# A change to a kernel

A Trainium2 kernel in raw Bass. Each change is traced through the code before it is run; then its result is given, and at the end why.

## The inputs

From the reference program:

~~~python
D_MODEL = 1024
BATCH = 1
SEQ = 256
DEPTH = 2
CHUNK = 64
D_MIX = D_MODEL
GM_WIDTH = D_MIX // 2
GM_HEADS = 8
GM_HEAD_DIM = GM_WIDTH // GM_HEADS
GM_BLOCK = 128
SB_WIDTH = D_MIX - GM_WIDTH
SB_HEADS = 8
SB_HEAD_DIM = SB_WIDTH // SB_HEADS
SB_BLOCK = 128
IN_COLS = 2 * GM_WIDTH + 3 * SB_WIDTH
PEER_HEADS = 8
PEER_QUERY_DIM = 256
PEER_HALF = PEER_QUERY_DIM // 2
N_KEYS = 128
N_EXPERTS = N_KEYS * N_KEYS
PEER_TOPK = 16
PEER_BLOCK = 128
ADA_SCALE = 0.5
EPS = 1e-6
N_EVEN = (DEPTH + 1) // 2
N_ODD = DEPTH // 2
D_FF = 2816
FFN_RES = 0.5
NORM_EPS = 1e-6
POOL_WINDOWS = (2, 4, 8, 16)
N_POOL_GROUPS = 4
POOL_WIDTH = D_MODEL // 2
POOL_GROUP = POOL_WIDTH // N_POOL_GROUPS
CONV_WIDTH = D_MODEL // 2
CONV_KERNEL = 31
AB_IN = POOL_WIDTH + 2 * CONV_WIDTH
AB_OUT = POOL_WIDTH + CONV_WIDTH
N_HEADS = 16
HEAD_DIM = 64
ATTN_WIDTH = N_HEADS * HEAD_DIM
N_IDX_HEADS = 8
IDX_DIM = 64
TOPK_MAX = 256
Q_BLOCK = 128
C_IN = sum(C_SPLITS)
REL_BUCKETS = 32
REL_MAX_DIST = 128
def setup_inputs(seed=0):
    out = dict(first_inputs(seed))
    for name, value in second_inputs(seed + 1).items():
        if name != "x":
            out[name + "_2"] = value
    for name, value in third_inputs(seed + 2).items():
        if name != "x":
            out[name + "_3"] = value
    return out
def setup_inputs(seed=0):
    import zlib
    import numpy as np
    out = dict(_drawn_inputs(seed))
    spreads = {}
    factors = {'d_skip_3': 2.758}
    for name, (base, spread) in spreads.items():
        noise = np.random.default_rng([zlib.crc32(name.encode()), seed]).standard_normal(out[name].shape)
        drawn = base * np.exp(spread * noise) if base else spread * noise
        out[name] = __import__('jax').numpy.asarray(drawn.astype(out[name].dtype))
    for name, factor in factors.items():
        out[name] = (out[name] * factor).astype(out[name].dtype)
    return out
~~~

## The kernel

This version passes the check below. Parts that the changes do not touch are left out, as marked.

~~~python
from collections import namedtuple
from contextlib import ExitStack, contextmanager
import math
import numpy as np
import concourse.bass as bass
from concourse import mybir
ALU = mybir.AluOpType
ACT = mybir.ActivationFunctionType
AX = mybir.AxisListType
F32 = mybir.dt.float32
F32R = mybir.dt.float32r
I32 = mybir.dt.int32
U32 = mybir.dt.uint32
P = 128
D = 1024
KT = D // P
SEQ = 256
NB = SEQ // P
HALF = D // 2
RING = 6
SLOT = 2048
BANK = 512
DFF = 2816
FF_COLS = 256
FF_STEPS = DFF // FF_COLS
EPS = 1e-6
# ... lines 27 to 31 left out
SIDE_RING = 6
SIDE_COLS = 1024
SIDE_GROUP = 2
# ... lines 35 to 47 left out
SSM_H = SSM_G * SSM_R
SSM_P = 64
def shape_constants():
    i = np.arange(P)
    eye = np.eye(P)
    before = i[:, None] < i[None, :]
    upto = i[:, None] <= i[None, :]
    strict3 = np.concatenate([before, np.ones((P, P)), before], 1)
    count = np.minimum(np.arange(SEQ)[None] + 1, np.array([2, 4, 8, 16])[:, None])
# ... lines 57 to 64 left out
    parts = {
# ... lines 66 to 75 left out
        "neghalf": np.full((P, 32), -0.5),
        "invcount": np.tile((1.0 / count[:, :16]).reshape(1, -1), (P, 1)),
# ... lines 78 to 80 left out
    for name, a in parts.items():
        where[name] = (at, at + a.shape[1])
        at += a.shape[1]
    return np.concatenate([np.asarray(a, np.float32) for a in parts.values()], 1), where
PARAM_GROUPS = [
    [("norm_mix", 16), ("norm_ffn", 16)],
    [("conv_w_3", 128)],
# ... lines 88 to 94 stand in the diff
    def __init__(self, nc, a):
        self.nc, self.a = nc, a
        self.ctx = ExitStack()
        self.n_stage = 0
    def sb(self, name, shape, dt=F32, ctx=None):
        if ctx is not None:
            name = f"{name}_{self.n_stage}"
        return (ctx or self.ctx).enter_context(self.nc.sbuf_tensor(name, shape, dt))
    def place(self):
        nc = self.nc
        consts, where = shape_constants()
        self.X = self.sb("X", [P, NB, D])
        self.hT = self.sb("hT", [P, KT, SEQ])
        self.ring = self.sb("ring", [P, RING, SLOT])
        self.cst = self.sb("cst", [P, consts.shape[1]])
# ... lines 110 to 112 left out
        self.ident = table("ident")
        self.anti = table("anti")
        self.upto = table("upto")
        self.after = table("after")
# ... lines 117 to 122 left out
        self.neghalf = table("neghalf")
        self.invcount = table("invcount")
        self.onehot = table("onehot")
        self.prm = self.sb("prm", [P, len(PARAM_GROUPS), P])
        self.ms = self.sb("ms", [P, NB])
        self.rstd = self.sb("rstd", [P, NB])
        self.mu = self.sb("mu", [P, NB])
        self.negmu = self.sb("negmu", [P, NB])
        self.xn = self.sb("xn", [P, NB, D])
        self.cact = self.sb("cact", [P, KT])
        self.first_mod = self.sb("first_mod", [P, 2 * KT])
        self.mod = self.sb("mod", [P, 48])
        self.modA = self.sb("modA", [P, 2, KT])
        self.gate = self.sb("gate", [P, 2, D])
        self.PS = self.ctx.enter_context(nc.psum_tensor("PS", [P, 8, BANK], F32))
        self.banks = [[nc.alloc_semaphore(f"stage{b}_{i}") for i in range(24)] for b in range(2)]
        self.w_landed = [nc.alloc_semaphore(f"w_landed{i}") for i in range(RING)]
        self.w_used = nc.alloc_semaphore("w_used")
        self.side_landed = [nc.alloc_semaphore(f"ada_landed{i}") for i in range(SIDE_RING)]
        self.side_used = nc.alloc_semaphore("ada_used")
        self.u_landed = [nc.alloc_semaphore(f"u_landed{i}") for i in range(URING)]
        self.v_landed = [nc.alloc_semaphore(f"v_landed{i}") for i in range(VRING)]
        self.u_used = nc.alloc_semaphore("u_used")
        self.v_used = nc.alloc_semaphore("v_used")
        self.gain_landed = nc.alloc_semaphore("gain_landed")
        self.gains = 0
    def col(self, name, j=0):
        for g, rows in enumerate(PARAM_GROUPS):
            at = 0
            for n, count in rows:
                if n == name:
                    return self.prm[:, g, at + j:at + count]
                at += count
        raise KeyError(name)
    def plan(self):
        a = self.a
        def lin(w, jobs):
            out = []
            for cols in jobs:
                cols = [cols] if isinstance(cols, tuple) else cols
                width = sum(n for _, n in cols)
                for g in range(w.shape[0] // 512):
                    rows = w[g * 512:(g + 1) * 512, :].rearrange("(k p) n -> p k n", p=P)
# ... lines 166 to 198 left out
        stages += [("ffn1_3", ffn(a["ffn1_w_gate_3"], a["ffn1_w_up_3"], a["ffn1_w_down_3"])),
                   ("ssm_in", lin(w3, [(6144, 32)] + [(2048 + c, 512) for c in range(0, 4096, 512)])),
                   ("ssm_z", lin(w3, full(2048) + [(6176 + c, 512) for c in range(0, 3072, 512)])),
                   ("ssm_out", lin(a["w_ssm_out_3"], full(D))),
                   ("att_out", lin(w3, [(9248 + c, 512) for c in range(0, 2048, 512)]) + lin(a["w_att_out_3"], full(D))),
                   ("mix3_out", lin(a["w_o_3"], full(D))),
# ... lines 205 to 209 left out
        self.landed_at, total = [], [0] * RING
        for n, chunk in enumerate(self.chunks):
            total[n % RING] += 16 * (len(chunk[1]) if chunk[0] == "lin" else 1)
            self.landed_at.append(total[n % RING])
        self.issued = self.taken = 0
    def load_weights(self, sp, name, side=None, hold=None, ahead=RING):
        end = self.chunk_end.get(name, self.taken)
        last = min(len(self.chunks), end + ahead)
        side_last = min(self.side_end, self.side_taken + side + SIDE_RING) if side is not None else self.side_issued
        side_first, first = self.side_issued, self.issued
        for n in range(first, last):
            due = side_last if name == "ahead" else side_first + -(-(side_last - side_first) * 3 * (n - first + 1) // (2 * (last - first)))
            self.load_side(sp, min(due, side_last))
            if hold and n == end:
                sp.wait_ge(*hold)
            if n >= RING:
                sp.wait_ge(self.w_used, n - RING + 1)
            slot = self.ring[:, n % RING, :]
            kind, what = self.chunks[n]
            if kind == "lin":
                for at, w, width, src in what:
                    dst = slot[:, 0:4 * width].rearrange("p (k n) -> p k n", k=4)[:, :, at:at + w]
                    sp.dma_start(dst, src).then_inc(self.w_landed[n % RING], 16)
            else:
                dst = slot.rearrange("p (k n) -> p k n", k=2)
                sp.dma_start(dst, what).then_inc(self.w_landed[n % RING], 16)
        self.load_side(sp, side_last)
        self.issued = max(first, last)
    def plan_side(self):
        order = [(0, 0), (0, 1), (0, 2), (1, 0), (1, 1), (1, 2)]
        self.side_chunks = [(l, g, k, h) for l, g in order for k in range(KT) for h in range(SIDE_GROUP)]
        self.side_issued = self.side_taken = self.side_end = 0
    def load_side(self, sp, upto):
        for n in range(self.side_issued, upto):
            if n >= SIDE_RING:
                sp.wait_ge(self.side_used, n - SIDE_RING + 1)
            l, g, k, h = self.side_chunks[n]
            c = (SIDE_GROUP * g + h) * SIDE_COLS
            sp.dma_start(self.side_ring[:, n % SIDE_RING, :],
                         self.a["ada_w"][l, k * P:(k + 1) * P, c:c + SIDE_COLS]).then_inc(self.side_landed[n % SIDE_RING], 16)
        self.side_issued = max(self.side_issued, upto)
    def sum_side(self, ve, count):
        for n in range(self.side_taken, self.side_taken + count):
            l, g, k, h = self.side_chunks[n]
            ve.wait_ge(self.side_landed[n % SIDE_RING], 16 * (n // SIDE_RING + 1))
            slot, acc, c = self.side_ring[:, n % SIDE_RING, :], self.side_acc[:, SIDE_GROUP * g + h, :], self.cact[:, k:k + 1]
            if k == 0:
                self.nc.vector.tensor_scalar(acc, slot, c, None, ALU.mult).then_inc(self.side_used, 1)
            else:
                self.nc.vector.scalar_tensor_tensor(acc, slot, c, acc, ALU.mult, ALU.add).then_inc(self.side_used, 1)
            if h == SIDE_GROUP - 1:
                self.nc.vector.drain()
        self.side_taken += count
    def sum_columns(self, out, v):
        for k in range(KT):
            ins = self.nc.tensor.matmul(out[:, k:k + 1], self.side_acc[:, v, k * P:(k + 1) * P], self.ones[:, 0:1],
                                        start=True, stop=True, skip_group_check=True)
        return ins
# ... lines 268 to 282 left out
    def stage(self, names, weights=None, side=None, hold=None, ahead=RING):
# ... lines 284 to 291 left out
            def _(pool):
                nc.gpsimd.sem_clear(range(other[0].num, other[-1].num + 1))
            if weights or side is not None:
                @block.sync
                def _(sp):
                    self.load_weights(sp, weights, side, hold, 2 if hold else ahead)
            yield block, namedtuple("StageSemaphores", names)(*mine[:len(names)])
    def norm_vector(self, ve, S, scale, shift, between=None):
        nc = self.nc
        for b in range(NB):
            nc.vector.tensor_tensor_reduce(self.xn[:, b, :], self.X[:, b, :], self.X[:, b, :], 1.0 / D, EPS,
                                           ALU.mult, ALU.add, self.ms[:, b:b + 1])
        nc.vector.drain().then_inc(S.n_ms, 1)
        if between:
            between()
        ve.wait_ge(S.n_rstd, 1)
        for b in range(NB):
            nc.vector.tensor_scalar(self.xn[:, b, :], self.X[:, b, :], self.rstd[:, b:b + 1], None,
                                    ALU.mult).then_inc(S.n_xn, 1)
        self.evacuate_tiles(ve, nc.vector, S, 1, scale, shift)
    def norm_gpsimd(self, pool, S):
        pool.wait_ge(S.n_ms, 1)
        self.nc.gpsimd.tensor_tensor(self.rstd[:], self.ms[:], self.neghalf[:, 0:NB], ALU.pow).then_inc(S.n_rstd, 1)
    def keep_clock(self, bank, count):
        for _ in range(count):
            self.nc.tensor.matmul(self.PS[:, bank, 0:P], self.ones, self.ident, start=True, stop=True, skip_group_check=True)
    def norm_tensor(self, pe, S, src=None, lead=17, pause=4, bank=2):
        nc = self.nc
        self.keep_clock(bank, lead)
        for b in range(NB):
            pe.wait_ge(S.n_xn, b + 1)
            for g in range(2):
                for j in range(4):
                    k = 4 * g + j
                    ins = nc.tensor.transpose(self.PS[:, 4 + 2 * b + g, j * P:(j + 1) * P],
# ... lines 327 to 336 stand in the diff
                    src = self.PS[:, 4 + 2 * b + g, j * P:(j + 1) * P]
                    bias = shift[:, k:k + 1] if shift is not None else 0.0
                    if odd:
                        if shift is None:
                            ins = ops.tensor_scalar(out, src, scale[:, k:k + 1], None, ALU.mult)
                        else:
                            ins = ops.tensor_scalar(out, src, scale[:, k:k + 1], bias, ALU.mult, ALU.add)
                    elif shift is None:
                        ins = ops.activation(out, src, ACT.Copy, scale=scale[:, k:k + 1])
                    else:
                        ins = ops.activation(out, src, ACT.Identity, bias=bias, scale=scale[:, k:k + 1])
                ins.then_inc(first if first is not None and b == 0 else S.n_hT, 1)
    def norm_scalar(self, act, S, scale, shift):
        self.evacuate_tiles(act, self.nc.scalar, S, 0, scale, shift)
    N_HT = 4
    def project(self, pe, S, jobs, actT, kts, first=0):
        nc = self.nc
        for j, (kind, w) in enumerate(jobs, first):
            pair = 2 * (j % 2)
            if j >= 2:
                pe.wait_ge((S.p_free0, S.p_free1)[j % 2], 2 * (j // 2))
# ... lines 358 to 374 left out
        self.half_slots, self.ahead, self.plain = slots, 0, ()
# ... lines 376 to 381 left out
    def weights_hi(self, act, S, first, last):
        for n in range(self.base + first, self.base + last):
# ... lines 384 to 388 left out
            self.nc.scalar.copy(self.w_hi_ring[:, i, :], self.ring[:, n % RING, :]).then_inc(S.w_hi, 1)
# ... lines 390 to 395 left out
    def tokens_hi(self, act, S, hh):
        act.drain()
        for g in range(2):
            if g == 1:
                act.wait_ge(S.n_hT, self.N_HT)
            self.nc.scalar.copy(hh[:, 4 * g:4 * g + 4, 0, :], self.hT[:, 4 * g:4 * g + 4, :]).then_inc(S.h_hi, 1)
# ... lines 402 to 407 left out
    def project_halves(self, pe, S, jobs, tok_hi, tok_lo, kts, first=0, ready=None):
        nc = self.nc
        for j, kind in enumerate(jobs, first):
            pair = 2 * (j % 2)
            if j >= 2:
                pe.wait_ge((S.p_free0, S.p_free1)[j % 2], 2 * (j // 2))
            for g in range(kts // 4):
# ... lines 415 to 422 left out
                for kk in range(4):
                    k = 4 * g + kk
                    st, sp = k == 0, k == kts - 1
                    if kind == "T":
                        for b in range(NB):
# ... lines 428 to 430 left out
                            ins = nc.tensor.matmul(out, tok_lo[:, k, tok], w_hi[:, kk, :], start=False, stop=sp, skip_group_check=True)
                    else:
                        for t in range(4):
                            out, col = self.PS[:, pair + t // 2, (t % 2) * SEQ:(t % 2 + 1) * SEQ], slice(t * P, (t + 1) * P)
                            nc.tensor.matmul(out, w_hi[:, kk, col], tok_hi[:, k, :], start=(st and t % 2 == 0), stop=False, skip_group_check=True)
                            nc.tensor.matmul(out, w_hi[:, kk, col], tok_lo[:, k, :], start=False, stop=False, skip_group_check=True)
                            ins = nc.tensor.matmul(out, w_lo[:, kk, col], tok_hi[:, k, :], start=False, stop=sp, skip_group_check=True)
                ins.then_inc(self.w_used, 1)
    def leave(self, eng, j, per=2):
        eng.wait_ge(self.w_used, self.base + (j + 1) * per)
    def bank(self, j, e):
# ... lines 442 to 504 stand in the diff
                "n_ms n_rstd n_tr hT_hi hT_split first_hi first_lo w_hi w_lo silu_done hid_ready hid_turned hid_hi hid_lo first_out l_mu l_ms l_var l_rstd", name) as (block, S):
            silu = self.sb("silu_gate", [P, NB, FF_COLS], ctx=ctx)
            hid = self.sb("hidden", [P, NB, FF_COLS], ctx=ctx)
            hidT_hi = self.sb("hiddenT_hi", [P, 2, SEQ], F32R, ctx=ctx)
            hidT_lo = self.sb("hiddenT_lo", [P, 2, SEQ], F32R, ctx=ctx)
            hT_hi = self.sb("hT_hi", [P, KT, SEQ], F32R, ctx=ctx)
            hT_lo = self.sb("hT_lo", [P, KT, SEQ], F32R, ctx=ctx)
# ... lines 512 to 514 left out
            if layer_norm:
                lnp = self.sb("ln_params", [P, 2, D], ctx=ctx)
                ln_landed = nc.alloc_semaphore("ln_landed_" + name)
            base = self.taken
            last = 3 * FF_STEPS - 1
# ... lines 520 to 522 left out
            def count(n, i, per):
# ... lines 524 to 531 left out
            def up(pe, c, i, parity, half, head=False):
                pe.wait_ge(*((S.first_lo, 1) if c == 0 else (S.w_lo, count(c + 1, i, 3 * WINDOWS))))
# ... lines 534 to 544 left out
            def turn(pe, s, i, parity):
                pe.wait_ge(S.hid_ready, count(s + 1, i, WINDOWS))
# ... lines 547 to 551 left out
            def down(pe, s, c, i, first=False):
                pe.wait_ge(S.w_lo, count(c + 1, i, 3 * WINDOWS))
                pe.wait_ge(*((S.hid_hi, s + 1) if c == last else (S.hid_lo, count(s + 1, i, WINDOWS))))
# ... lines 555 to 572 left out
            def _(pe):
# ... lines 574 to 579 left out
                for g in range(2):
                    for b in range(NB):
# ... lines 582 to 585 left out
                        ins.then_inc(S.n_tr, 1)
# ... lines 587 to 761 left out
            def _(pool):
                if layer_norm:
                    self.layer_norm_gpsimd(pool, S)
                else:
                    self.norm_gpsimd(pool, S)
    def copy_tiles(self, eng, copy, S, odd):
        for b in range(NB):
            eng.wait_ge(S.n_tr, 2 * b + odd + 1)
            copy(self.hT[:, 4 * odd:4 * odd + 4, b * P:(b + 1) * P],
                 self.PS[:, 4 + 2 * b + odd, :].rearrange("p (k n) -> p k n", k=4)).then_inc(S.n_hT, 1)
# ... lines 772 to 777 left out
    def layer_norm_gpsimd(self, pool, S):
        nc = self.nc
        for b in range(NB):
            pool.wait_ge(S.l_var, b + 1)
            nc.gpsimd.tensor_tensor(self.rstd[:, b:b + 1], self.mu[:, b:b + 1], self.neghalf[:, b:b + 1], ALU.pow).then_inc(S.l_rstd, 1)
    def layer_norm_center(self, lnp, b):
        self.nc.vector.scalar_tensor_tensor(self.xn[:, b, :], self.X[:, b, :], self.negmu[:, b:b + 1], lnp[:, 0, :], ALU.add, ALU.mult)
    def layer_norm_variance(self, ve, S, b):
        ve.wait_ge(S.l_ms, b + 1)
        self.nc.vector.tensor_scalar(self.mu[:, b:b + 1], self.ms[:, b:b + 1], 1.0 / D, LN_EPS, ALU.mult, ALU.add).then_inc(S.l_var, 1)
# ... lines 788 to 793 left out
    def final_norm(self, lead):
        nc = self.nc
        with self.stage("ms rstd done") as (block, S):
            g = self.gate[:, 0, :]
            @block.tensor
            def _(pe):
                self.keep_clock(0, lead)
            @block.vector
            def _(ve):
                for b in range(NB):
                    nc.vector.tensor_tensor_reduce(self.xn[:, b, :], self.X[:, b, :], self.X[:, b, :], 1.0 / D, EPS,
                                                   ALU.mult, ALU.add, self.ms[:, b:b + 1])
                nc.vector.drain().then_inc(S.ms, 1)
                ve.wait_ge(S.rstd, 1)
                ve.wait_ge(self.gain_landed, 16 * self.gains)
                for b in range(NB):
                    nc.vector.scalar_tensor_tensor(self.X[:, b, :], self.X[:, b, :], self.rstd[:, b:b + 1], g,
                                                   ALU.mult, ALU.mult)
            @block.gpsimd
            def _(pool):
                pool.wait_ge(S.ms, 1)
                nc.gpsimd.tensor_tensor(self.rstd[:], self.ms[:], self.neghalf[:, 0:NB], ALU.pow).then_inc(S.rstd, 1)
    def store(self, out):
        nc = self.nc
        stored = nc.alloc_semaphore("stored")
        with self.stage("") as (block, S):
            @block.scalar
            def _(act):
                act.dma_start(out[0].rearrange("(b p) d -> p b d", p=P), self.X[:]).then_inc(stored, 16)
                act.wait_ge(stored, 16)
    def mixer(self, l):
        nc, a = self.nc, self.a
        with ExitStack() as ctx:
            U = self.sb("gelu_u", [P, NB, HALF], ctx=ctx)
            V = self.sb("gelu_v", [P, NB, HALF], ctx=ctx)
            QT = self.sb("stick_qT", [P, 4, SEQ], ctx=ctx)
            KT_ = self.sb("stick_kT", [P, 4, SEQ], ctx=ctx)
            SV = self.sb("stick_v", [P, NB, HALF], ctx=ctx)
            Y = self.sb("mixed", [P, NB, D], ctx=ctx)
            vgain = self.sb("v_gain", [P, HALF], ctx=ctx)
            ws = self.sb("gm_w", [P, HEADS, P], ctx=ctx)
            sq = self.sb("v_squares", [P, NB, HALF], ctx=ctx)
            vms = self.sb("v_ms", [P, NB * HEADS], ctx=ctx)
            vrs = self.sb("v_rstd", [P, NB * HEADS], ctx=ctx)
            v3 = lambda t: t.rearrange("p b (h c) -> p (b h) c", h=HEADS)
            halves = Y[:].rearrange("p b (g n) -> p (b g) n", g=2)
            ms4 = self.sb("group_ms", [P, 4], ctx=ctx)
# ... lines 841 to 852 stand in the diff
                @block.scalar
                def _(act):
                    act.dma_start(vgain[:], a["gm_vnorm"][l].partition_broadcast(P)).then_inc(side, 16)
# ... lines 856 to 862 stand in the diff
                            nc.scalar.activation(dst[:, e, :], self.bank(j, e), ACT.Gelu_apprx_tanh).then_inc(self.freed(S, j), 1)
                    nc.scalar.preload_act_table_set("natural_log_exp_and_others")
                    self.leave(act, 4)
                    for e in range(2):
                        nc.scalar.copy(SV[:, e, :], self.bank(4, e)).then_inc(self.freed(S, 4), 1)
                @block.vector
                def _(ve):
                    nc.vector.tensor_tensor(self.mod[:, 0:2 * KT], self.first_mod[:], bias[:, 0:2 * KT], ALU.add)
# ... lines 871 to 877 stand in the diff
                        self.sum_side(ve, count)
                        left -= count
                        self.leave(ve, j)
                        for e in range(2):
                            nc.vector.tensor_scalar(dst[:, 2 * e:2 * e + 2, :].rearrange("p t n -> p (t n)"),
                                                    self.bank(j, e), scale, None, ALU.mult).then_inc(self.freed(S, j), 1)
                        if j == 2:
                            ve.wait_ge(S.p_free1, 2)
                            nc.vector.tensor_tensor(sq[:], V[:], V[:], ALU.mult)
                            nc.vector.drain()
                            nc.vector.tensor_reduce(vms[:], v3(sq[:]), AX.X, ALU.add)
                            nc.vector.drain()
                            nc.vector.tensor_scalar(vms[:], vms[:], 1.0 / 64, EPS, ALU.mult, ALU.add).then_inc(S.v_ms, 1)
                        else:
                            ve.wait_ge(S.v_rstd, 1)
                            nc.vector.tensor_tensor(v3(V[:]), v3(V[:]), vrs[:].unsqueeze(2).to_broadcast([P, NB * HEADS, 64]), ALU.mult)
                            nc.vector.drain()
                            ve.wait_ge(side, 64)
                            nc.vector.tensor_tensor(V[:], V[:], vgain[:].unsqueeze(1).to_broadcast([P, NB, HALF]), ALU.mult)
# ... lines 897 to 903 stand in the diff
                            side=0 if l == 0 else None) as (block, S):
                wT = self.sb("gm_wT", [P, HEADS, P], ctx=inner)
                W3 = 3 * P
                AHEAD = 4
                z_banks = (0, 1, 6, 7)
                ab = self.sb("stick_abs", [P, AHEAD, W3], ctx=inner)
                sp = self.sb("stick_softplus", [P, AHEAD, W3], ctx=inner)
# ... lines 911 to 914 left out
                def _(pe):
# ... lines 916 to 926 left out
                    def sums(h):
# ... lines 928 to 930 left out
                        nc.tensor.matmul(Z[:, P:SEQ], self.ones, lk[:, SEQ:W3], start=False, stop=True,
                                         skip_group_check=True).then_inc(S.summed, 1)
# ... lines 933 to 941 left out
                    self.sum_columns(self.PS[:, 4, 0:KT], 3).then_inc(S.column3, 1)
                    for h in range(HEADS):
                        sums(h)
                        if h == 0:
                            pe.wait_ge(S.column3, 2)
                            pe.wait_ge(side, 64)
# ... lines 948 to 963 left out
                    self.sum_columns(self.PS[:, 0, 0:KT], 4).then_inc(S.column4, 1)
# ... lines 965 to 967 left out
                def _(act):
                    def log_keep(h):
# ... lines 970 to 975 left out
                        nc.scalar.activation(sp[:, i, :], sp[:, i, :], ACT.Ln, bias=1.0).then_inc(S.sp, 1)
# ... lines 977 to 1044 left out
            with self.stage("n_ms n_rstd n_xn n_tr n_hT p_free0 p_free1 summed columns spread gates", f"mix_out{l}",
                            side=group if l == 0 else None) as (block, S):
# ... lines 1047 to 1064 left out
                def _(act):
                    act.wait_ge(S.n_xn, 1)
                    self.norm_scalar(act, S, gains[:], None)
                    if l == 0:
                        act.wait_ge(S.columns, 1)
                        nc.scalar.copy(self.first_mod[:], self.PS[:, 4, 0:2 * KT])
# ... lines 1071 to 1096 left out
                def _(pool):
                    pool.wait_ge(S.n_ms, 1)
                    nc.gpsimd.tensor_tensor(rs4[:], ms4[:], self.neghalf[:, 0:4], ALU.pow).then_inc(S.n_rstd, 1)
# ... lines 1100 to 1116 left out
    def peer(self, l):
        nc, a = self.nc, self.a
        with ExitStack() as ctx:
# ... lines 1120 to 1125 left out
            side = nc.alloc_semaphore(f"peer_side{l}")
# ... lines 1127 to 1152 left out
            def columns(p):
# ... lines 1154 to 1157 left out
            summed = [n for n in range(slots) if n not in tail]
# ... lines 1159 to 1185 left out
            def pairs(ve, S, p):
# ... lines 1187 to 1233 left out
            with self.stage(
# ... lines 1235 to 1237 left out
                QT = self.sb("peer_qT", [P, 2, LISTS, SEQ], ctx=ctx)
# ... lines 1239 to 1245 left out
                shift = self.mod[:, 3 * KT:4 * KT]
# ... lines 1247 to 1315 left out
                def _(act):
# ... lines 1317 to 1353 left out
                    for p, (b, h, heads) in enumerate(work):
# ... lines 1355 to 1360 left out
                        for n in range(start[p], start[p] + TOPK * heads):
                            if n not in tail:
# ... lines 1363 to 1365 left out
                                ins = nc.scalar.activation(diag[:, r % NDIAG, :], self.ident, ACT.Copy,
                                                           scale=wts[:, column(n):column(n) + 1])
# ... lines 1368 to 1489 left out
    def pool_conv(self):
        nc, a = self.nc, self.a
        PAD = KERN - 1
        with ExitStack() as ctx:
# ... lines 1494 to 1501 left out
            side = nc.alloc_semaphore("pool_w_landed")
# ... lines 1503 to 1508 left out
                def _(pe):
                    self.norm_tensor(pe, S, lead=23, pause=11)
                    self.project_halves(pe, S, ["F"] * 3, hh[:, :, 0, :], hh[:, :, 1, :], KT, ready=S.h_lo)
                    self.keep_clock(7, 9)
                @block.scalar
                def _(act):
                    act.dma_start(pw[:], a["pool_w_2"][0].rearrange("g c d -> c g d")).then_inc(side, 16)
                    self.weights_hi(act, S, 0, 2)
                    self.norm_scalar(act, S, gain, None)
                    self.tokens_hi(act, S, hh)
                    self.weights_hi(act, S, 2, 6)
                    self.leave(act, 2)
                    for e in range(2):
                        nc.scalar.activation(sig[:, 2 * e:2 * e + 2, :].rearrange("p t n -> p (t n)"), self.bank(2, e),
                                             ACT.Sigmoid).then_inc(S.sig, 1)
# ... lines 1524 to 1540 left out
                def _(pool):
                    self.norm_gpsimd(pool, S)
            with self.stage("diag conv_pe pool_in pool_mm pool_out mean_mm centred var_mm c_var c_rstd c_diag c_spread zn conv_out sq w_hi w_lo y_pool y_hi y_conv") as (block, S):
# ... lines 1544 to 1551 left out
                sq = sig
# ... lines 1553 to 1611 left out
                def _(ve):
# ... lines 1613 to 1638 left out
                    scale = self.col("pool_scale_2")
# ... lines 1640 to 1664 left out
                def _(pool):
                    pool.wait_ge(S.c_var, 1)
                    nc.gpsimd.tensor_tensor(self.rstd[:], self.ms[:], self.neghalf[:, 0:NB], ALU.pow).then_inc(S.c_rstd, 1)
            self.output_projection("ab_out", YT_hi, YT_lo, 2)
    def output_projection(self, name, YT_hi, YT_lo, ahead):
        self.ahead = ahead
        with self.stage("p_free0 p_free1 w_hi w_lo", name) as (block, S):
            @block.tensor
            def _(pe):
                self.project_halves(pe, S, ["T"] * 2, YT_hi, YT_lo, KT)
            @block.scalar
            def _(act):
                self.weights_hi(act, S, self.ahead, 4)
            @block.vector
            def _(ve):
                self.weights_lo(ve, S, self.ahead, 4)
                self.plain_residual(ve, S)
    def attention(self, block, S, ctx, heads, dh, QT, KT_, V, mask, bias, YT_hi, YT_lo):
        nc = self.nc
        W3 = 3 * P
        AHEAD = 4
# ... lines 1686 to 1692 left out
        def rows(h):
# ... lines 1694 to 1769 left out
        def _(act):
# ... lines 1771 to 1776 left out
            def turned(h):
# ... lines 1778 to 1794 left out
    def sparse_attention(self):
# ... lines 1796 to 1798 left out
        with ExitStack() as ctx:
            QT = self.sb("dsa_qT", [P, KT, SEQ], ctx=ctx)
            KT_ = self.sb("dsa_kT", [P, KT, SEQ], ctx=ctx)
            V = self.sb("dsa_v", [P, NB, D], ctx=ctx)
# ... lines 1803 to 1810 left out
            side = nc.alloc_semaphore("dsa_side")
# ... lines 1812 to 1814 left out
            with ExitStack() as inner, self.stage(
# ... lines 1816 to 1822 left out
                def _(pe):
# ... lines 1824 to 1829 left out
                    for g in range(2):
                        slot = self.take(pe)[:, 0:4 * 136].rearrange("p (k n) -> p k n", k=4)
                        for kk in range(4):
                            k = 4 * g + kk
                            st, sp = k == 0, k == KT - 1
# ... lines 1835 to 1851 left out
                def _(act):
# ... lines 1853 to 1868 left out
                    for j in (3, 5, 7):
                        self.weights_hi(act, S, 2 * j + 2, 2 * j + 4 if j < 7 else 2 * j + 3)
                        dst = {3: QT[:, 4:8], 5: KT_[:, 4:8], 7: V[:, :, BANK:]}[j]
# ... lines 1872 to 1882 left out
                def _(ve):
# ... lines 1884 to 1895 left out
                    def evacuate(j):
                        dst = {2: QT[:, 0:4], 4: KT_[:, 0:4], 6: V[:, :, 0:BANK]}[j]
# ... lines 1898 to 1947 left out
                def _(pool):
                    self.norm_gpsimd(pool, S)
# ... lines 1950 to 1954 left out
                def _(pe):
                    pe.wait_ge(side, 48)
# ... lines 1957 to 1966 left out
    def hybrid(self):
        nc = self.nc
        with ExitStack() as ctx:
            YS = self.gate
            QT = self.sb("moba_qT", [P, KT, SEQ], ctx=ctx)
            hh = self.sb("tokens_halves", [P, KT, 2, SEQ], F32R, ctx=ctx)
            KT_ = self.xn[:].rearrange("p b (k n) -> p (b k) n", n=SEQ)
            V = self.hT[:].rearrange("p (b k) n -> p b (k n)", b=NB)
# ... lines 1975 to 1977 left out
    def mamba(self, ctx, YS, QT, KT_, V, hh):
        nc, a = self.nc, self.a
        XS = self.sb("ssm_x", [P, NB, SSM_D], ctx=ctx)
        with ExitStack() as scan:
# ... lines 1982 to 1984 left out
            rows = self.sb("ssm_rows", [P, 3, SSM_H], ctx=scan)
            side = nc.alloc_semaphore("ssm_rows_landed")
# ... lines 1987 to 1990 left out
            with ExitStack() as inner, self.stage(
# ... lines 1992 to 2022 left out
                def _(act):
# ... lines 2024 to 2038 left out
                    def silu(i):
# ... lines 2040 to 2042 left out
                    def turned(i):
# ... lines 2044 to 2051 left out
                    for i in range(8):
# ... lines 2053 to 2057 left out
                        for e in range(2):
                            raw = self.bank(i + 1, e).rearrange("p (t n) -> p t n", t=2)
                            nc.scalar.copy(XB[i % 2][:, 2 * e:2 * e + 2, 3:], raw)
                            for t in range(2):
                                c = 4 * i + 2 * e + t
                                ins = nc.scalar.activation(CO[:, c, :], raw[:, t, :], ACT.Identity, bias=bias[:, c:c + 1],
                                                           scale=taps[:, 3, c:c + 1])
# ... lines 2065 to 2139 left out
                def _(pool):
                    for n, (c, g) in enumerate(work):
                        if n >= 2:
                            pool.wait_ge(S.seg, n - 1)
                        for r in range(SSM_R // 2):
                            h = SSM_R * g + r
                            ins = nc.gpsimd.tensor_scalar(lhs[:, n % 2, r, :], self.after, DA[:, c, h:h + 1], None, ALU.mult)
                        ins.then_inc(S.lhs, 1)
# ... lines 2148 to 2250 left out
    def mamba_output(self, ctx, XS, YS, QT, KT_, V, hh):
# ... lines 2252 to 2254 left out
        with ExitStack() as inner, self.stage("p_free0 p_free1 w_hi w_lo z z_used g_ms g_rstd g_y turned scaled out_hi out_lo", "ssm_z") as (block, S):
# ... lines 2256 to 2262 left out
            ZJOBS, QJOBS, KJOBS, AHEAD = 4, 2, 2, 2
# ... lines 2264 to 2288 left out
            def _(act):
# ... lines 2290 to 2303 left out
                for j in range(ZJOBS, VJOB):
                    self.weights_hi(act, S, 2 * j + 2, 2 * j + 4)
                    self.leave(act, j)
                    for e in range(2):
                        t = 4 * (j % 2) + 2 * e
                        dst = (QT if j < ZJOBS + QJOBS else KT_)[:, t:t + 2, :].rearrange("p t n -> p (t n)")
# ... lines 2310 to 2357 left out
            def _(pool):
                pool.wait_ge(S.g_ms, 1)
                nc.gpsimd.tensor_tensor(grs[:], gms[:], self.neghalf[:, 0:NB * SSM_G], ALU.pow).then_inc(S.g_rstd, 1)
        self.ahead = 2
        with self.stage("p_free0 p_free1 w_hi w_lo", "ssm_out") as (block, S):
            @block.tensor
            def _(pe):
                self.project_halves(pe, S, ["T"] * 2, YT_hi, YT_lo, 16)
            @block.scalar
            def _(act):
                self.weights_hi(act, S, self.ahead, 6)
                for j in range(2):
                    self.weights_hi(act, S, 6 + 3 * j, 9 + j)
                    self.leave(act, j, per=4)
                    for e in range(2):
                        nc.scalar.copy(YS[:, e, j * BANK:(j + 1) * BANK], self.bank(j, e)).then_inc(self.freed(S, j), 1)
            @block.vector
            def _(ve):
                self.weights_lo(ve, S, self.ahead, 10)
    def moba(self, ctx, YS, QT, KT_, V, hh):
# ... lines 2378 to 2383 left out
        side = nc.alloc_semaphore("moba_side")
# ... lines 2385 to 2387 left out
        self.ahead = 2
# ... lines 2389 to 2394 left out
            def _(pe):
                self.project_halves(pe, S, ["T"] * 4, hh[:, :, 0, :], hh[:, :, 1, :], KT)
                self.project_halves(pe, S, ["T"] * 2, YT_hi, YT_lo, KT, first=4)
                self.keep_clock(7, 9)
            @block.scalar
            def _(act):
                act.dma_start(bg, a["b_gate_3"].partition_broadcast(P)).then_inc(side, 16)
                act.dma_start(lnp[:, 0, :], a["ln2_g_3"].partition_broadcast(P)).then_inc(side, 16)
                act.dma_start(lnp[:, 1, :], a["ln2_b_3"].partition_broadcast(P)).then_inc(side, 16)
                for i in range(4):
                    self.weights_hi(act, S, 2 * i + 2, 2 * i + 4)
                    act.wait_ge(S.pre, i + 1)
                    nc.scalar.activation(gate(i), gate(i), ACT.Sigmoid).then_inc(S.sig, 1)
                self.weights_hi(act, S, 10, 13)
# ... lines 2409 to 2434 left out
        self.ahead = 1
        with self.stage("n_tr h_hi h_lo p_free0 p_free1 w_hi w_lo l_mu l_ms l_var l_rstd", "mix3_out") as (block, S):
            @block.tensor
            def _(pe):
                for g in range(2):
                    for b in range(NB):
                        for j in range(4):
                            k = 4 * g + j
                            ins = nc.tensor.transpose(self.PS[:, 4 + 2 * b + g, j * P:(j + 1) * P], YA[:, b, k * P:(k + 1) * P], self.ident)
                        ins.then_inc(S.n_tr, 1)
                self.keep_clock(3, 7)
                pe.wait_ge(S.h_lo, 4)
                self.project_halves(pe, S, ["T"] * 2, hh[:, :, 0, :], hh[:, :, 1, :], KT)
                self.keep_clock(7, 36)
            @block.scalar
            def _(act):
                for i in range(4):
                    g, b = i // 2, i % 2
                    act.wait_ge(S.n_tr, i + 1)
                    nc.scalar.copy(hh[:, 4 * g:4 * g + 4, 0, b * P:(b + 1) * P],
                                   self.PS[:, 4 + 2 * b + g, :].rearrange("p (k n) -> p k n", k=4)).then_inc(S.h_hi, 1)
                self.weights_hi(act, S, self.ahead, 4)
                self.layer_norm_scalar(act, S)
# ... lines 2458 to 2488 left out
            def _(pool):
                self.layer_norm_gpsimd(pool, S)
    def build(self, out):
        a = self.a
        with self.ctx:
            self.place()
            self.plan()
            self.plan_side()
            group = KT * SIDE_GROUP
            for l in range(2):
# ... lines 2499 to 2506 stand in the diff
            for l in range(2):
                cols = slice(KT * l, KT * (l + 1))
                self.ffn(f"ffn1_{l}", self.col("ffn1_norm_2")[:, cols])
                if l == 0:
                    self.pool_conv()
                else:
                    self.sparse_attention()
                self.ffn(f"ffn2_{l}", self.col("ffn2_norm_2")[:, cols], gain_next=a["final_norm_2"] if l == 1 else None)
# ... lines 2515 to 2532 left out
~~~

## The check

Each version is built for the chip and then run in the instruction-level simulator with its race detector on. The run must end, and the outputs must be finite and agree with the reference within bounds. A version can fail by a data race, a semaphore race, a deadlock, NaN or inf, wrong values, a read of memory that it has not written, or a refusal by the build. The simulator fills memory that was never written with NaN and refuses most reads of bytes that still belong to an earlier tile.

## Change 1, to the kernel above

~~~diff
--- before.py
+++ after.py
@@ -88,7 +88,7 @@
     [("conv_w_2", KERN * 4)],
     [("gm_bs", 16), ("out_norm_a", 8), ("out_norm_b", 8), ("ffn1_norm_2", 16), ("mix_norm_2", 16),
      ("ffn2_norm_2", 16), ("conv_b_2", 4), ("conv_ln_g_2", 4), ("conv_ln_b_2", 4), ("pool_scale_2", 4)],
-    [("ssm_norm_w_3", 16), ("conv_b_3", 32), ("c", 8)],
+    [("ssm_norm_w_3", 16), ("conv_b_3", 32)],
     [("ada_b", 96)],
 ]
 class Program:
@@ -327,10 +327,11 @@
                                               (src or self.xn)[:, b, k * P:(k + 1) * P], self.ident)
                 ins.then_inc(S.n_tr, 1)
         self.keep_clock(bank, pause)
-    def evacuate_tiles(self, eng, ops, S, odd, scale, shift, first=None):
+    def evacuate_tiles(self, eng, ops, S, odd, scale, shift, first=None, turned=False):
         for b in range(NB):
             for g in (odd,):
-                eng.wait_ge(S.n_tr, 2 * b + g + 1)
+                if not turned:
+                    eng.wait_ge(S.n_tr, 2 * b + g + 1)
                 for j in range(4):
                     k = 4 * g + j
                     out = self.hT[:, k, b * P:(b + 1) * P]
@@ -442,63 +443,82 @@
         return self.PS[:, 2 * (j % 2) + e, :]
     def freed(self, S, j):
         return (S.p_free0, S.p_free1)[j % 2]
-    def load_constants(self):
+    def begin(self):
         nc, a = self.nc, self.a
-        with ExitStack() as ctx, self.stage("rows turned turned_out") as (block, S):
+        group = KT * SIDE_GROUP
+        with ExitStack() as ctx, self.stage("rows c_turned turned turned_out silu sq ms rstd xn x_turned summed columns", "ahead", side=group, ahead=2) as (block, S):
             rows = self.sb("param_rows", [P, len(PARAM_GROUPS), P], ctx=ctx)
+            crow = self.sb("c_rows", [KT, P], ctx=ctx)
+            c_landed = nc.alloc_semaphore("c_landed")
+            x_landed = nc.alloc_semaphore("x_landed")
             loads = nc.alloc_semaphore("const_landed")
-            dmas = [(self.cst[:], a["shape_consts"])] + [
-                (self.X[:], a["x"][0].rearrange("(b p) d -> p b d", p=P))]
-            for g, group in enumerate(PARAM_GROUPS):
+            dmas = [(self.cst[:, P:], a["shape_consts"][:, P:])]
+            for g, group_rows in enumerate(PARAM_GROUPS):
                 at = 0
-                for name, count in group:
+                for name, count in group_rows:
                     src = a[name]
                     flat = src.rearrange(" ".join("abc"[:len(src.shape)]) + " -> (" + " ".join("abc"[:len(src.shape)]) + ")")
                     dmas.append((rows[at:at + count, g, :], flat.rearrange("(r p) -> r p", p=P)))
                     at += count
-            @block.sync
-            def _(sp):
-                sp.wait_ge(loads, 16 * len(dmas))
-                self.load_side(sp, SIDE_RING)
+            pairs = len(PARAM_GROUPS) // 2
+            @block.scalar
+            def _(act):
+                act.dma_start(crow[:], a["c"].rearrange("a d -> (a d)").rearrange("(k p) -> k p", p=P)).then_inc(c_landed, 16)
+                act.dma_start(self.cst[:, 0:P], a["shape_consts"][:, 0:P]).then_inc(c_landed, 16)
+                act.dma_start(self.X[:], a["x"][0].rearrange("(b p) d -> p b d", p=P)).then_inc(x_landed, 16)
+                nc.scalar.preload_act_table_set("silu_and_others")
+                act.wait_ge(S.c_turned, 1)
+                nc.scalar.activation(self.cact[:], self.PS[:, 3, 0:KT], ACT.Silu).then_inc(S.silu, 1)
+                act.wait_ge(S.rows, 1)
+                for dst, src in dmas:
+                    act.dma_start(dst, src).then_inc(loads, 16)
+                act.wait_ge(x_landed, 16)
+                for b in range(NB):
+                    nc.scalar.activation(self.xn[:, b, :], self.X[:, b, :], ACT.Square, accum_out=self.ms[:, b:b + 1])
+                nc.scalar.drain().then_inc(S.sq, 1)
+                act.wait_ge(S.rstd, 1)
+                for b in range(NB):
+                    nc.scalar.activation(self.xn[:, b, :], self.X[:, b, :], ACT.Copy, scale=self.rstd[:, b:b + 1]).then_inc(S.xn, 1)
+                act.wait_ge(S.columns, 1)
+                nc.scalar.copy(self.first_mod[:], self.PS[:, 3, 0:2 * KT])
             @block.vector
             def _(ve):
                 nc.vector.memset(rows[:], 0.0).then_inc(S.rows, 1)
+                ve.wait_ge(S.silu, 1)
+                self.sum_side(ve, group // 2)
                 ve.wait_ge(S.turned, 1)
-                for g in range(len(PARAM_GROUPS)):
-                    ins = nc.vector.tensor_copy(self.prm[:, g, :], self.PS[:, g, 0:P])
+                for g in range(pairs):
+                    ins = nc.vector.tensor_copy(self.prm[:, 2 * g:2 * g + 2, :].rearrange("p g n -> p (g n)"), self.PS[:, g, 0:2 * P])
                 ins.then_inc(S.turned_out, 1)
-            @block.scalar
-            def _(act):
-                act.wait_ge(S.rows, 1)
-                for dst, src in dmas:
-                    act.dma_start(dst, src).then_inc(loads, 16)
-                act.wait_ge(loads, 16 * len(dmas))
+                self.sum_side(ve, group // 2)
+                nc.vector.drain().then_inc(S.summed, 1)
+            @block.gpsimd
+            def _(pool):
+                pool.wait_ge(S.sq, 1)
+                nc.gpsimd.tensor_scalar(self.ms[:], self.ms[:], 1.0 / D, EPS, ALU.mult, ALU.add)
+                nc.gpsimd.drain()
+                pool.wait_ge(loads, 16 * len(dmas))
+                nc.gpsimd.tensor_tensor(self.rstd[:], self.ms[:], self.neghalf[:, 0:NB], ALU.pow).then_inc(S.rstd, 1)
             @block.tensor
             def _(pe):
+                pe.wait_ge(c_landed, 32)
+                nc.tensor.transpose(self.PS[:, 3, 0:KT], crow[:], self.ident[0:KT, 0:KT]).then_inc(S.c_turned, 1)
                 pe.wait_ge(loads, 16 * len(dmas))
                 for g in range(len(PARAM_GROUPS)):
-                    ins = nc.tensor.transpose(self.PS[:, g, 0:P], rows[:, g, :], self.ident)
+                    ins = nc.tensor.transpose(self.PS[:, g // 2, (g % 2) * P:(g % 2 + 1) * P], rows[:, g, :], self.ident)
                 ins.then_inc(S.turned, 1)
-    def ada_start(self):
-        nc = self.nc
-        group = KT * SIDE_GROUP
-        with self.stage("silu summed columns", "ahead", side=group) as (block, S):
-            @block.scalar
-            def _(act):
-                nc.scalar.activation(self.cact[:], self.col("c"), ACT.Silu).then_inc(S.silu, 1)
-                act.wait_ge(S.columns, 1)
-                nc.scalar.copy(self.first_mod[:], self.PS[:, 0, 0:2 * KT])
-            @block.vector
-            def _(ve):
-                ve.wait_ge(S.silu, 1)
-                self.sum_side(ve, group)
-                nc.vector.drain().then_inc(S.summed, 1)
-            @block.tensor
-            def _(pe):
+                for b in range(NB):
+                    pe.wait_ge(S.xn, b + 1)
+                    for k in range(KT):
+                        nc.tensor.transpose(self.PS[:, 4 + 2 * b + k // 4, (k % 4) * P:(k % 4 + 1) * P],
+                                            self.xn[:, b, k * P:(k + 1) * P], self.ident)
+                pe.wait_ge(S.turned_out, 1)
+                pe.wait_ge(self.side_used, group - 4)
+                self.keep_clock(2, 18)
                 pe.wait_ge(S.summed, 1)
-                self.sum_columns(self.PS[:, 0, 0:KT], 0)
-                self.sum_columns(self.PS[:, 0, KT:2 * KT], 1).then_inc(S.columns, 1)
-                self.keep_clock(1, 14)
+                self.sum_columns(self.PS[:, 3, 0:KT], 0)
+                self.sum_columns(self.PS[:, 3, KT:2 * KT], 1).then_inc(S.columns, 1)
+                self.keep_clock(2, 6)
     def ffn(self, name, gain=None, layer_norm=None, after=4, gain_next=None):
         nc = self.nc
         with ExitStack() as ctx, self.stage(
@@ -841,12 +861,15 @@
             side = nc.alloc_semaphore(f"mixer_side{l}")
             group = KT * SIDE_GROUP
             bias = self.col("ada_b")[:, 6 * KT * l:]
-            with self.stage("n_ms n_rstd n_xn n_tr n_hT p_free0 p_free1 v_ms v_rstd", f"mix_in{l}", side=2 * group,
-                            ahead=4) as (block, S):
+            with self.stage("n_ms n_rstd n_xn n_tr n_hT p_free0 p_free1 v_ms v_rstd n_mod", f"mix_in{l}", side=2 * group,
+                            ahead=0) as (block, S):
                 jobs = [("T", 512), ("T", 512), ("F", 512), ("F", 512), ("T", 512)]
                 @block.tensor
                 def _(pe):
-                    self.norm_tensor(pe, S)
+                    if l == 0:
+                        self.keep_clock(2, 12)
+                    else:
+                        self.norm_tensor(pe, S)
                     pe.wait_ge(S.n_hT, self.N_HT)
                     self.project(pe, S, jobs, self.hT, KT)
                     self.keep_clock(4, 6)
@@ -856,7 +879,8 @@
                     act.dma_start(ws[:], a["gm_ws"][l].rearrange("h t s -> t h s")).then_inc(side, 16)
                     for i, v in enumerate((2, 5)):
                         act.dma_start(self.gate[:, i, :], a["ada_b"][l, v * D:(v + 1) * D].partition_broadcast(P)).then_inc(side, 16)
-                    self.norm_scalar(act, S, self.modA[:, 0, :], self.mod[:, 0:KT])
+                    act.wait_ge(S.n_mod, 1)
+                    self.evacuate_tiles(act, nc.scalar, S, 0, self.modA[:, 0, :], self.mod[:, 0:KT], turned=(l == 0))
                     for j, dst in enumerate((U, V)):
                         self.leave(act, j)
                         for e in range(2):
@@ -871,7 +895,11 @@
                     nc.vector.drain()
                     nc.vector.scalar_tensor_tensor(self.modA[:, 0, :], self.mod[:, KT:2 * KT], 1.0,
                                                    self.col("norm_mix")[:, KT * l:KT * (l + 1)], ALU.add, ALU.mult)
-                    self.norm_vector(ve, S, self.modA[:, 0, :], self.mod[:, 0:KT])
+                    nc.vector.drain().then_inc(S.n_mod, 1)
+                    if l == 0:
+                        self.evacuate_tiles(ve, nc.vector, S, 1, self.modA[:, 0, :], self.mod[:, 0:KT], turned=True)
+                    else:
+                        self.norm_vector(ve, S, self.modA[:, 0, :], self.mod[:, 0:KT])
                     left = 2 * group
                     for j, dst, scale in ((2, QT, 0.125), (3, KT_, 1.0)):
                         count = left * 5 // 8 if j == 2 else left // 2
@@ -897,7 +925,8 @@
                     self.sum_side(ve, left)
                 @block.gpsimd
                 def _(pool):
-                    self.norm_gpsimd(pool, S)
+                    if l == 1:
+                        self.norm_gpsimd(pool, S)
                     pool.wait_ge(S.v_ms, 1)
                     nc.gpsimd.tensor_tensor(vrs[:], vms[:], self.neghalf[:, 0:NB * HEADS], ALU.pow).then_inc(S.v_rstd, 1)
             with ExitStack() as inner, self.stage("scores sp keep summed expo att pv wT wT_out gated mixed column3 column4", f"attention{l}",
@@ -2499,8 +2528,7 @@
                 with ExitStack() as ada:
                     self.place_side(ada, (4 - 2 * l) * group)
                     if l == 0:
-                        self.load_constants()
-                        self.ada_start()
+                        self.begin()
                     self.mixer(l)
                 self.peer(l)
             self.final_norm(25)
~~~

### Trace

1. Hunks in order.
- `PARAM_GROUPS` loses `("c", 8)`. Six groups remain.
- `evacuate_tiles` gets `turned`, which skips the wait on `n_tr`.
- `load_constants` and `ada_start` merge into `begin`. It adds `crow`, `c_landed`, `x_landed` and twelve stage semaphores. Parameters turn in banks 0 to 2, c and the column sums use bank 3, X uses banks 4 to 7, and the clock matmuls use bank 2. The stage is `"ahead", side=group, ahead=2`, where `ahead` was the default RING = 6.
- `mix_in` gets `n_mod` and `ahead=0` (was 4). For l = 0, PE only keeps the clock.
- ACT waits for `n_mod` and then evacuates with `turned=(l == 0)`.
- DVE drains into `n_mod`. For l = 0 it evacuates the tiles that are already turned.
- Pool runs `norm_gpsimd` only for l = 1.
- `build` calls `begin`.

2. Does anything still need `col("c")`? Its printed reader was `ada_start`, which is gone. `cact` now comes from `self.PS[:, 3, 0:KT]`. The source `crow` [8, 128] and `ident[0:8, 0:8]` give [128, 8], a legal transpose. PE waits `c_landed` 32, the full count of two DMAs. Whether `ident` sits in columns 0 to 127 of `cst` depends on left-out lines of `parts`.

3. Parameters: g = 0 goes to bank 0 columns 0:128, g = 1 to bank 0 columns 128:256, and g = 5 to bank 2 columns 128:256. `pairs` = 3, and copy g moves 256 columns into `prm[:, 2g:2g+2]`. The indices agree. DVE waits `turned`, which the last transpose increments, and the Trainium skill says matmuls complete in program order. The later `keep_clock(2, 18)` writes bank 2 after `pe.wait_ge(S.turned_out, 1)`, so bank 2 does not collide.

4. Bank 3: ACT reads columns 0:8 for Silu, and PE rewrites them in `sum_columns`. PE waits `summed`, and DVE reaches that only after `ve.wait_ge(S.silu, 1)`. That orders the rewrite after the read. ACT reads the bank again after `columns`.

5. The norm in `begin`: ACT squares X after `x_landed` 16, accumulates into `ms`, and drains into `sq`. Pool scales `ms` in place, drains, waits for all `loads` (which bring `neghalf`), and raises to the power into `rstd`. ACT overwrites `xn` only after its own drain and `rstd`. PE waits `xn` b+1 and writes banks 4 to 7. ACT's wait on `columns` follows those transposes on PE's queue, so they have completed by then.

6. Does `begin` finish? SP runs `load_weights("ahead", side=16, ahead=2)`: end = 0, last = 2, and side_last = 0 + 16 + 6 = 22, provided `side_end` is at least that. `place_side(ada, 64)` and the uses 16 + 32 + 0 + 16 = 64 fit. With name "ahead", due is 22 at once. Side chunk 21 waits `side_used` 16. DVE sums 8, waits `turned` (fed by ACT's DMAs, not by SP), and sums 8 more, giving 16. PE's wait for `group - 4` = 12 is met. SP then loads weight chunks 0 and 1. The stage ends with `issued` = 2, `side_issued` = 22, `side_taken` = 16 and `side_used` = 16.

7. In `mix_in0`, can SP still load in step with DVE? There are five jobs of 512 columns, and each has 1024/512 = 2 chunks, so end = 10. With `ahead=0`, last = 10 and first = 2. side_last = 16 + 32 + 6 = 54. The side difference is 54 - 22 = 32 over 8 weight chunks, so due = 22 + ceil(32·3·m/16) = 22 + 6m, with m = n - 1.
- n = 2: due 28. The last side chunk, 27, waits `side_used` 22.
- n = 3: due 34, waits up to 28.
- n = 4: due 40, waits up to 34.
- n = 5: due 46. Chunk 42 waits 37, and chunk 45 waits 40.
`self.load_side(sp, min(due, side_last))` stands before the DMA of weight chunk n, on one queue.

8. How far does DVE get by then? After its evacuation it has left = 32, and at j = 2 count = 32·5//8 = 20. `self.sum_side(ve, count)` brings `side_used` to 16 + 20 = 36. Then `self.leave(ve, j)` waits `w_used` base + (2 + 1)·2 = 6, with base 0 in this first weight stage. The next sums, 6 at j = 3, come after this wait.

9. Can `w_used` reach 6? Job 2 takes weight chunks 4 and 5, and PE must use chunk 5. SP issues chunk 5 only after side chunks 40 to 45. Chunk 40 needs 35 and chunk 41 needs 36, both met. Chunk 42 needs `side_used` 37. DVE has given 36 and stands at `leave(2)`. So SP waits for DVE, DVE waits for PE, and PE waits for the landing of weight chunk 5, which SP has not issued. No other printed instruction increments `side_used`.

10. Could the old numbers show the count misread? Before, the "ahead" stage loaded six weight chunks, so `mix_in0` ran n = 6 to 13, again with 6 side chunks per weight chunk. Chunks 4 and 5 were already there, so `leave(2)` passed. Sums then reached 42 before `leave(3)`, which needs chunk 7, whose due 34 needs only 28. The old order moves. Cutting `ahead` to 2 and 0 shifts the same side schedule four weight chunks earlier, onto chunks that job 2 needs.

11. The other changes, briefly. `n_hT` for l = 0 gets 2 from ACT (banks 4, 6) and 2 from DVE (banks 5, 7), which is `N_HT` = 4. ACT's read of `modA` is held by `n_mod`, and DVE's by its own drain. PE's `keep_clock(2, 12)` touches neither engine's bank. For l = 1, `n_mod` comes before `n_ms` on DVE, and ACT's wait on it blocks nobody upstream. Pool skips `norm_gpsimd` for l = 0, and nobody waits on `n_rstd` there.

12. Weighing: no race or bad operand was found in `begin`. The cycle SP → DVE → PE → SP in `mix_in0` follows from fixed counts (37 wanted, 36 given) and does not depend on timing. The unseen interior of `project` could only matter if it took fewer chunks than two per job, which `leave` contradicts. The forecast is a hang in the first mixer input stage.

Verdict before the run: it deadlocks (chance of passing: 5 in 100).

### Result

The version deadlocked.

~~~text
DeadlockException: Deadlock detected!
simulate(): machine quiescent with 46 timeline(s) still parked — deadlock:
  core 0 I-328: parked on SemWait { wait: SyncWait { sync_type: semaphore, id: 161, ant_name: Some("ada_used"), wait_mode: sem_ge_imm, wait_value: Some(37), wait_reg: None }, receive_overhead_ns: 0 }
  core 0 I-430: parked on SemWait { wait: SyncWait { sync_type: semaphore, id: 153, ant_name: Some("w_landed5"), wait_mode: sem_ge_imm, wait_value: Some(16), wait_reg: None }, receive_overhead_ns: 29 }
  core 0 I-529: parked on SemWait { wait: SyncWait { sync_type: semaphore, id: 154, ant_name: Some("w_used"), wait_mode: sem_ge_imm, wait_value: Some(10), wait_reg: None }, receive_overhead_ns: 8 }
[cut]
~~~

## Trying a fix

Step 9 found this fault. `ada_used` at 37 is SP before side chunk 42, with 36 given; `w_landed5` at 16 is PE waiting for weight chunk 5. `w_used` at 10 is ACT's `self.leave(act, 4)`; DVE's wait for 6 is in the cut part. `ahead=2` in `begin` set it off.

~~~diff
--- before.py
+++ after.py
@@ -447,5 +447,5 @@
         nc, a = self.nc, self.a
         group = KT * SIDE_GROUP
-        with ExitStack() as ctx, self.stage("rows c_turned turned turned_out silu sq ms rstd xn x_turned summed columns", "ahead", side=group, ahead=2) as (block, S):
+        with ExitStack() as ctx, self.stage("rows c_turned turned turned_out silu sq ms rstd xn x_turned summed columns", "ahead", side=group) as (block, S):
             rows = self.sb("param_rows", [P, len(PARAM_GROUPS), P], ctx=ctx)
             crow = self.sb("c_rows", [KT, P], ctx=ctx)
~~~

`begin` then issues weight chunks 0 to 5, so `leave(2)` is met. In `mix_in0`, due is 34, 46, 54 before chunks 6, 7, 8, needing `side_used` 28, 40, 48. DVE gives 36, then 42 before `leave(3)`, and 48 after it, which waits for chunk 7 only. `ahead=0` stays. The margin at 48 is nil. `mix_in1` rests on left-out peer stages; with two or six chunks ahead its counts close too. A race hidden by the hang is the remaining risk. Chance of passing: 85 in 100.

The patched version passed the check.

The run confirms that the counts close with six weight chunks issued in `begin`; the patched version was not run on a chip. The patch cures the fault and gives up the shortened prefetch there, while `ahead=0` in `mix_in` stays. "`ahead=2` in `begin` set it off" is half of it: with the old `ahead=4` in `mix_in`, `due` would be 22 + 4m, which closes too. The forecast's `mix_in1` counts guess at left-out lines.

## Why change 1 failed

One queue issues in order, so a side chunk whose count is short by one also blocks every weight chunk behind it. The rule comes from the code: `load_side` stands before the weight DMA in `load_weights`. Before the change, the `"ahead"` stage had issued the weight chunks that job 2 takes. A chip would likely hang too (not run): the Trainium skill's page "Debugging Trainium Hangs" lists unsatisfiable semaphore waits as a usual cause of a hang.

The trace in hindsight. The forecast of the trace was right. Step 9 decided it, on steps 7 and 8, which hold. In step 1 the twelve stage semaphores are the whole list of `begin`, and six of them already stood in the two old stages. The doubt in step 12 about the inside of `project` is settled: the message's numbers fit two chunks per job and base 0. Steps 2 (place of `ident`), 6 (`side_end`) and 8 (base 0) rested on left-out lines; the printed counts agree with the last two. Step 10 names what protected the earlier kernel, and the patched version restores that depth in `begin`.

To carry over. When a prefetch depth is changed and two rings are filled from one in-order queue, recompute for each weight chunk the highest side count waited for before it, and compare it with the sums the consumer makes before it waits, directly or through another engine, for that chunk.
